# Order of the token-form roundings and of the first pair's weight preparation at the start of the hand-ordered gate GEMM

A Trainium2 kernel in Tile, reviewed for correctness before it was run.

## The reference

~~~python
import jax, jax.numpy as jnp
from jax import lax
import numpy as np
D_MODEL = 1024
BATCH = 1
SEQ = 1024
DEPTH = 1
CONV_CH = D_MODEL
CONV_WIDTH = 31
N_HEADS = 16
HEAD_DIM = 64
ATTN_DIM = N_HEADS * HEAD_DIM
DILATION_GROUPS = ((128, 1), (512, 4), (2048, 16))
ATTN_BLOCK = 128
D_FF = 2816
FFN_CONV_WIDTH = 3
EPS = 1e-6
SPLITS = (2 * CONV_CH, 2 * CONV_CH + ATTN_DIM, 2 * CONV_CH + 2 * ATTN_DIM, 2 * CONV_CH + 3 * ATTN_DIM)
IN_COLS = 2 * CONV_CH + 3 * ATTN_DIM + 2 * D_MODEL
kernel_name = "hybrid_conformer_conv_dilated_attn_block"
def rms_norm(x, g):
    xf = x.astype(jnp.float32)
    xf = xf * lax.rsqrt(jnp.mean(xf * xf, axis=-1, keepdims=True) + EPS)
    return (xf * g.astype(jnp.float32)).astype(x.dtype)
def causal_depthwise_conv(u, w, b):
    width, ch = w.shape
    out = lax.conv_general_dilated(
        u, w[:, None, :].astype(u.dtype), window_strides=(1,), padding=[(width - 1, 0)],
        dimension_numbers=('NWC', 'WIO', 'NWC'), feature_group_count=ch)
    return out + b.astype(u.dtype)
def alibi_slopes(n_heads):
    return 2.0 ** (-8.0 * jnp.arange(1, n_heads + 1, dtype=jnp.float32) / n_heads)
def dilated_window_attention(q, k, v, slopes, window, dilation):
    B, S, H, Dh = q.shape
    n_back = window // dilation
    L = S // dilation
    nb = -(-L // ATTN_BLOCK)
    Lp = nb * ATTN_BLOCK
    def to_sub(t):
        t = t.reshape(B, L, dilation, H, Dh).transpose(0, 2, 1, 3, 4).reshape(B * dilation, L, H, Dh)
        t = jnp.pad(t, ((0, 0), (0, Lp - L), (0, 0), (0, 0)))
        return t.reshape(B * dilation, nb, ATTN_BLOCK, H, Dh)
    def with_prev(t):
        prev = jnp.pad(t, ((0, 0), (1, 0), (0, 0), (0, 0), (0, 0)))[:, :-1]
        return jnp.concatenate([prev, t], axis=2)
    qb = to_sub(q)
    kc = with_prev(to_sub(k))
    vc = with_prev(to_sub(v))
    scores = jnp.einsum('nbqhd,nbkhd->nbhqk', qb, kc)
    steps = (jnp.arange(ATTN_BLOCK)[:, None] + ATTN_BLOCK) - jnp.arange(2 * ATTN_BLOCK)[None, :]
    valid = (steps >= 0) & (steps <= n_back)
    first_block = (jnp.arange(nb) == 0)[:, None, None]
    prev_cols = (jnp.arange(2 * ATTN_BLOCK) < ATTN_BLOCK)[None, None, :]
    valid = valid[None] & ~(first_block & prev_cols)
    dist = (steps * dilation).astype(jnp.float32)
    scores = scores - slopes[:, None, None] * dist
    scores = jnp.where(valid[None, :, None], scores, -jnp.inf)
    m = jnp.max(scores, axis=-1, keepdims=True)
    p = jnp.exp(scores - m)
    den = jnp.sum(p, axis=-1)
    o = jnp.einsum('nbhqk,nbkhd->nbqhd', p, vc) / jnp.swapaxes(den, 2, 3)[..., None]
    lse = jnp.swapaxes(m[..., 0] + jnp.log(den), 2, 3)
    def from_sub(t):
        rest = t.shape[3:]
        t = t.reshape(B, dilation, Lp, *rest)[:, :, :L]
        return jnp.swapaxes(t, 1, 2).reshape(B, S, *rest)
    return from_sub(o), from_sub(lse)
def setup_inputs(seed: int = 0) -> dict:
    key = jax.random.key(seed)
    ks = jax.random.split(key, 18)
    f32 = jnp.float32
    def nrm(k, shape, scale):
        return jax.random.normal(k, shape, f32) * scale
    return {
        'x': nrm(ks[0], (BATCH, SEQ, D_MODEL), 1.0),
        'norm1_g': 1.0 + nrm(ks[1], (DEPTH, D_MODEL), 0.1),
        'w_in': nrm(ks[2], (DEPTH, D_MODEL, IN_COLS), D_MODEL ** -0.5),
        'gate_b': nrm(ks[3], (DEPTH, 2 * D_MODEL), 0.02),
        'conv_w': nrm(ks[4], (DEPTH, CONV_WIDTH, CONV_CH), CONV_WIDTH ** -0.5),
        'conv_b': nrm(ks[5], (DEPTH, CONV_CH), 0.02),
        'conv_norm_g': 1.0 + nrm(ks[6], (DEPTH, CONV_CH), 0.1),
        'w_conv_out': nrm(ks[7], (DEPTH, CONV_CH, D_MODEL), CONV_CH ** -0.5),
        'q_norm_g': 1.0 + nrm(ks[8], (DEPTH, HEAD_DIM), 0.1),
        'k_norm_g': 1.0 + nrm(ks[9], (DEPTH, HEAD_DIM), 0.1),
        'w_attn_out': nrm(ks[10], (DEPTH, ATTN_DIM, D_MODEL), ATTN_DIM ** -0.5),
        'w_out': nrm(ks[11], (DEPTH, D_MODEL, D_MODEL), D_MODEL ** -0.5),
        'norm2_g': 1.0 + nrm(ks[12], (DEPTH, D_MODEL), 0.1),
        'w_up': nrm(ks[13], (DEPTH, D_MODEL, 2 * D_FF), D_MODEL ** -0.5),
        'ffn_conv_w': nrm(ks[14], (DEPTH, FFN_CONV_WIDTH, 2 * D_FF), FFN_CONV_WIDTH ** -0.5),
        'ffn_conv_b': nrm(ks[15], (DEPTH, 2 * D_FF), 0.02),
        'w_down': nrm(ks[16], (DEPTH, D_FF, D_MODEL), D_FF ** -0.5),
    }
def reference(x, norm1_g, w_in, gate_b, conv_w, conv_b, conv_norm_g, w_conv_out,
              q_norm_g, k_norm_g, w_attn_out, w_out, norm2_g, w_up, ffn_conv_w,
              ffn_conv_b, w_down):
    B, S, _ = x.shape
    slopes = alibi_slopes(N_HEADS)
    for l in range(DEPTH):
        h = rms_norm(x, norm1_g[l])
        z = h @ w_in[l].astype(h.dtype)
        glu_in, q, k, v, gate_logits = jnp.split(z, SPLITS, axis=-1)
        a_val, a_gate = jnp.split(glu_in, 2, axis=-1)
        a = a_val * jax.nn.sigmoid(a_gate)
        a = causal_depthwise_conv(a, conv_w[l], conv_b[l])
        a = jax.nn.silu(rms_norm(a, conv_norm_g[l]))
        y_a = a @ w_conv_out[l].astype(a.dtype)
        q = rms_norm(q.reshape(B, S, N_HEADS, HEAD_DIM), q_norm_g[l]).astype(jnp.float32) * HEAD_DIM ** -0.5
        k = rms_norm(k.reshape(B, S, N_HEADS, HEAD_DIM), k_norm_g[l]).astype(jnp.float32)
        v = v.reshape(B, S, N_HEADS, HEAD_DIM).astype(jnp.float32)
        outs, lses = [], []
        for window, dilation in DILATION_GROUPS:
            o_g, lse_g = dilated_window_attention(q, k, v, slopes, window, dilation)
            outs.append(o_g)
            lses.append(lse_g)
        mix = jax.nn.softmax(jnp.stack(lses), axis=0)
        o = jnp.einsum('gbsh,gbshd->bshd', mix, jnp.stack(outs))
        o = o.astype(x.dtype).reshape(B, S, ATTN_DIM)
        y_b = o @ w_attn_out[l].astype(o.dtype)
        g = jax.nn.sigmoid(gate_logits + gate_b[l].astype(gate_logits.dtype))
        g_a, g_b = jnp.split(g, 2, axis=-1)
        x = x + (g_a * y_a + g_b * y_b) @ w_out[l].astype(x.dtype)
        h = rms_norm(x, norm2_g[l])
        u = causal_depthwise_conv(h @ w_up[l].astype(h.dtype), ffn_conv_w[l], ffn_conv_b[l])
        u_val, u_gate = jnp.split(u, 2, axis=-1)
        x = x + (jax.nn.silu(u_gate) * u_val) @ w_down[l].astype(x.dtype)
    return x
_drawn_inputs = setup_inputs
def setup_inputs(seed=0):
    import zlib
    import numpy as np
    out = dict(_drawn_inputs(seed))
    spreads = {}
    factors = {'gate_b': 8.0, 'conv_b': 4.126, 'q_norm_g': 4.121, 'k_norm_g': 3.58, 'ffn_conv_b': 4.043}
    for name, (base, spread) in spreads.items():
        noise = np.random.default_rng([zlib.crc32(name.encode()), seed]).standard_normal(out[name].shape)
        drawn = base * np.exp(spread * noise) if base else spread * noise
        out[name] = __import__('jax').numpy.asarray(drawn.astype(out[name].dtype))
    for name, factor in factors.items():
        out[name] = (out[name] * factor).astype(out[name].dtype)
    return out
~~~

## The kernel before

This version passed the check below.

Parts that the change does not touch are left out, as marked.

~~~python
from collections import deque
from contextlib import ExitStack
import numpy as np
import concourse.bass as bass
import concourse.bacc as bacc
import concourse.tile as tile
from concourse import mybir
from concourse.bass_utils import run_bass_kernel_spmd
from concourse.masks import make_identity
from concourse._compat import with_exitstack
F32 = mybir.dt.float32
F32R = mybir.dt.float32r
AF = mybir.ActivationFunctionType
ALU = mybir.AluOpType
AX = mybir.AxisListType
PSUM = bass.MemoryType.PSUM
DRAM = bass.MemoryType.DRAM
P = 128
D = 1024
T = 1024
KT = D // P
H = 16
DH = 64
DFF = 2816
FT = DFF // P
CW = 31
FW = 3
EPS = 1e-6
LAG = 2
WARM = 7
FILL = (0.8, 2.2, 0.6, 0.6, 0.4, 1.7, 0.8, 0.9)
FIRST = 1.0
BACK = 5
SHARE = 0.6
PLAIN = (10, 11)
LATE = (12, 13, 14, 15)
PAIRS = ((0, 1), (2, 3), (4, 5), (6, 7), (8, 9))
COVER = 15
C_CW = 0
C_CB = C_CW + KT * CW
C_CG = C_CB + KT
C_GB = C_CG + KT
C_FW = C_GB + 2 * KT
C_FB = C_FW + 2 * FT * FW
C_QG = C_FB + 2 * FT
C_KG = C_QG + 1
C_N = C_KG + 1
@with_exitstack
def block_kernel(ctx: ExitStack, tc: tile.TileContext, x, xT, x0, g2, pack, mask,
# ... lines 50 to 52 left out
    cst = ctx.enter_context(tc.tile_pool(name="cst", bufs=1))
    wp = ctx.enter_context(tc.tile_pool(name="wp", bufs=1))
    psA = ctx.enter_context(tc.tile_pool(name="psA", bufs=2, space=PSUM))
    psB = ctx.enter_context(tc.tile_pool(name="psB", bufs=4, space=PSUM))
    dr = ctx.enter_context(tc.tile_pool(name="dr", bufs=1, space=DRAM))
    def big_ps(name):
        return psA.tile([P, T], F32, tag="A", name=name)
    def bank_ps(name):
        return psB.tile([P, 512], F32, tag="B", name=name)
    pk = cst.tile([P, C_N], F32, name="pk")
    ident = cst.tile([P, P], F32, name="ident")
    ones = cst.tile([P, P], F32, name="ones")
    mhalf = cst.tile([P, 8], F32, name="mhalf")
    qkg = cst.tile([P, 1], F32, name="qkg")
    def split(hi, lo, src):
        act.activation(hi, src, AF.Copy)
        dve.tensor_tensor(out=lo, in0=src, in1=hi.bitcast(F32), op=ALU.subtract)
    def stage(src, name):
        raw = wp.tile([P, 1024], F32, tag="raw", bufs=4, name=f"raw_{name}")
        sp.dma_start(raw.rearrange("p (a b) -> p a b", a=src.shape[1]) if len(src.shape) == 3 else raw, src)
        return raw
    def wsplit(src, name):
        hi = wp.tile([P, 1024], F32R, tag="whi", bufs=4, name=f"hi_{name}")[:, : src.shape[1]]
        lo = wp.tile([P, 1024], F32R, tag="wlo", bufs=4, name=f"lo_{name}")[:, : src.shape[1]]
        split(hi, lo, src)
        return hi, lo
    def wpiece(src, name, raw=None):
        raw = stage(src, name) if raw is None else raw
        hi, lo = wsplit(raw, name)
        if len(src.shape) == 3:
            hi = hi.rearrange("p (a b) -> p a b", a=src.shape[1])
            lo = lo.rearrange("p (a b) -> p a b", a=src.shape[1])
        return hi, lo
    def rstd_of(dst, ssq, n, tmp):
        dve.tensor_scalar(tmp, ssq, 1.0 / n, EPS, op0=ALU.mult, op1=ALU.add)
        pool.tensor_tensor(out=dst, in0=tmp, in1=mhalf[:, : tmp.shape[1]], op=ALU.pow)
    def gemm_half(o, w, actT, half):
        hi, lo = w
# ... lines 91 to 109 left out
    def product(o, wh, wl, bh, bl, start):
        for k in range(4):
            pe.matmul(o, wh[:, k, :], bh[:, k, :], start=(start and k == 0), stop=False, skip_group_check=not start)
            pe.matmul(o, wh[:, k, :], bl[:, k, :], start=False, stop=False, skip_group_check=not start)
            end = pe.matmul(o, wl[:, k, :], bh[:, k, :], start=False, stop=(k == 3), skip_group_check=not start)
        return end
    four = lambda t: t.rearrange("p (a b) -> p a b", b=P)
    def spill(dst, src):
        sp.dma_start(dst.bitcast(F32), src.bitcast(F32))
    def fetch(dst, src):
        sp.dma_start(dst.bitcast(F32), src.bitcast(F32))
    dq = [[dr.tile([P, 4, T], F32R, name=f"dq{i}_{a}") for a in range(2)] for i in range(2)]
    dk = [[dr.tile([P, 4, T], F32R, name=f"dk{i}_{a}") for a in range(2)] for i in range(2)]
    dv = [dr.tile([P, 8, 8, P], F32R, name=f"dv{i}") for i in range(2)]
    dh = dr.tile([P, KT, T], F32, name="dh")
    db12 = [dr.tile([P, 4, 512], F32R, name=f"db12_{i}") for i in range(2)]
    dgate = [dr.tile([P, T], F32, name=f"dgate{i}") for i in range(16)]
    da = dr.tile([P, KT, T], F32, name="da")
    dya = [dr.tile([P, T], F32, name=f"dya{i}") for i in range(8)]
    do_ = [dr.tile([P, KT, T], F32, name=f"do{i}") for i in range(2)]
    dff = [dr.tile([P, T], F32, name=f"dff{i}") for i in range(FT)]
    dx2 = [dr.tile([P, D], F32, name=f"dx2_{i}") for i in range(8)]
    dform = [[dr.tile([P, 1024], F32R, name=f"dform{f}_{i}") for i in range(7)] for f in range(3)]
    HALVES = (slice(0, 512), slice(512, 1024))
# ... lines 134 to 154 left out
    def side_steps(hT, da, firsts, seconds):
        aT = []
        uses = []
        def ask_weights(src, name):
            raw = stage(src, name)
            hi = wp.tile([P, 1024], F32R, tag="whi", bufs=4, name=f"hi_{name}")
            lo = wp.tile([P, 1024], F32R, tag="wlo", bufs=4, name=f"lo_{name}")
# ... lines 162 to 169 left out
        def gate(c, half):
            def go(w):
                gp = bank_ps(f"gate_{c}_{half}")
                if c in seconds and half == 1:
                    if not aT:
                        aT.extend(hb_tiles(hb1, "aT"))
                    each = KT // len(seconds)
# ... lines 177 to 182 left out
                sg = cst.tile([P, 512], F32, tag="f2", bufs=2, name=f"gs_{c}_{half}")
# ... lines 184 to 187 left out
        def conv_out(c, half):
            def go(w):
# ... lines 190 to 196 left out
                ya = cst.tile([P, 512], F32, tag="f2", bufs=2, name=f"ya_{c}_{half}")
# ... lines 198 to 213 left out
        src = {n: w for w, n, _ in uses}
        last = {n: i for i, (_, n, _) in enumerate(uses)}
        got = {}
        for i, (_, n, go) in enumerate(uses):
            while len(got) < min(len(keys), keys.index(n) + 3):
                k = len(got)
                if k >= 4 and last[keys[k - 4]] >= i:
                    break
                w = ask_weights(src[keys[k]], keys[k])
# ... lines 223 to 228 left out
            yield from go(w)
    def load_split(dst, src, half, name, ks=range(0, KT, 2)):
        for k in ks:
            raw = stage(src[:, k : k + 2, half * 512 : half * 512 + 512], f"{name}{half}{k}")
            split(dst[0][half][:, k : k + 2, :], dst[1][half][:, k : k + 2, :],
                  raw.rearrange("p (a b) -> p a b", a=2))
    edge = ctx.enter_context(tc.tile_pool(name="edge", bufs=1, side="right"))
    edge.tile([P, 248], F32, name="edge")
    hb1_cm = tc.tile_pool(name="hb1", bufs=1, side="right", reuse_waits="tile")
    hb1 = hb1_cm.__enter__()
    def hb_tiles(pl, name):
        t = [[pl.tile([P, KT, 512], F32R, tag=f"hb{a}{h}", name=f"{name}{a}{h}") for a in range(2)]
             for h in range(2)]
        return [[t[h][a] for h in range(2)] for a in range(2)]
    p1a_cm = tc.tile_pool(name="ph1a", bufs=1, side="right")
    p1a = p1a_cm.__enter__()
    p1_cm = tc.tile_pool(name="ph1", bufs=1)
    p1 = p1_cm.__enter__()
    if True:
        t4 = lambda name, dt=F32: p1a.tile([P, 1024], dt, tag="t4", bufs=4, name=name)
        g1c = p1.tile([P, KT], F32, name="g1c")
        bias2 = p1.tile([P, KT], F32, name="bias2")
        xt_ = [[p1.tile([P, CW - 1 + T], F32, tag="apad", bufs=10, name=f"xT{half}_{i}") for i in range(4)]
# ... lines 252 to 257 left out
        raw0 = [wp.tile([P, 1024], F32, tag="raw", bufs=4, name=f"raw_gv{n}") for n in range(4)]
# ... lines 259 to 269 left out
        def natural(tt):
            xn[tt] = t4(f"xn_{tt}") if tt > 1 else p1.tile([P, CW - 1 + T], F32, tag="apad", bufs=10, name=f"xn_{tt}")[:, 0:T]
# ... lines 272 to 283 left out
        st1 = p1.tile([P, 2, 8], F32, name="st1")
        fr = p1.tile([P, 8], F32R, name="fr")
        ones_r = p1.tile([P, P], F32R, name="ones_r")
# ... lines 287 to 297 left out
        def diagonals(half):
            c = slice(4 * half, 4 * half + 4)
            dgs[half] = [p1.tile([P, 527], F32R, tag="csum", bufs=1, name=f"dg_{half}")[:, 0:512],
                         p1.tile([P, T], F32R, tag="sqacc", bufs=1, name=f"dgl_{half}")[:, 0:512]]
# ... lines 302 to 309 left out
        def high(half, k, scale=None):
            kw = {} if scale is None else {"scale": scale}
            act.activation(hT[0][half][:, k, :], xk(half, k), AF.Copy, **kw)
        def raw_high(k):
# ... lines 314 to 326 left out
        wfirst = [[wp.tile([P, 1024], F32R, tag=t, bufs=4, name=f"{t}_gv{n}") for n in range(4)] for t in ("whi", "wlo")]
# ... lines 328 to 332 left out
        glu0 = {}
        def pair(c, half, ks, passes, which):
            o = glu0[c, half][which]
            at = slice((2 * c + which) * P, (2 * c + which + 1) * P)
            for k in ks:
                for wa, ha in passes:
                    pe.matmul(o, of_piece(wfirst[wa], k)[:, at], hT[ha][half][:, k, :],
# ... lines 340 to 342 left out
        def padded(c):
            a = p1.tile([P, CW - 1 + T], F32, tag="apad", bufs=10, name=f"apad_{c}")
            apad.append(a.rearrange("p (s m) -> p s m", s=2))
            pool.memset(apad[c][:, :, 0:15], 0.0)
        def gated(c, half, raw):
# ... lines 348 to 350 left out
            g, v = glu0.pop((c, half))
            sg = t4(f"sg_{c}_{half}")[:, 0:512]
            if raw:
                dve.tensor_tensor(out=sg, in0=g, in1=rows[half], op=ALU.mult)
# ... lines 355 to 366 left out
        ENG = mybir.EngineType
        HH, HL, LH = ((0, 0),), ((0, 1),), ((1, 0),)
        a, b = range(4), range(4, 8)
        with tc.manual_schedule(engines={ENG.Activation, ENG.DVE, ENG.PE}):
# ... lines 371 to 416 left out
            rows[0] = p1.tile([P, T], F32, tag="sqacc", bufs=1, name="rb")[:, 0:512]
# ... lines 418 to 438 left out
        for c in range(2, 8):
            padded(c)
            sg = t4(f"sg_{c}")
            gp = big_ps(f"glug_{c}")
            wg = wpiece(w_ch[8 + c], f"g{c}", raw2[0] if c == 2 else None)
# ... lines 444 to 457 left out
        sqacc = p1.tile([P, T], F32, tag="sqacc", bufs=1, name="sqacc")
        taps = pk[:, C_CW : C_CW + KT * CW].rearrange("p (c j) -> p c j", c=KT)
        both = p1.tile([P, KT, 16], F32, name="both")
        def conv_branch():
# ... lines 462 to 465 left out
            for c in range(8):
                acc = p1.tile([P, CW - 1 + T], F32, tag="apad", bufs=10, name=f"cacc_{c}")[:, 0:T]
                e, s_ = acc[:, 0:512], acc[:, 512:1024]
                o = p1.tile([P, 513], F32, tag="codd", bufs=2, name=f"codd_{c}")
                z = p1.tile([P, 527], F32, tag="csum", bufs=1, name=f"csum_{c}")
# ... lines 471 to 476 left out
                for out_, src, w, n in ((e, ze, we, 16), (o, zo, wo, 15), (s_, z, ws, 16)):
                    size = out_.shape[1]
                    if src is zo:
                        dve.tensor_tensor(out=z, in0=ze, in1=zo, op=ALU.add)
                        act.activation(s_, z[:, 0:512], AF.Identity, bias=bias2[:, c : c + 1], scale=ws(0))
# ... lines 482 to 495 left out
        def qkv_head(ch, tt, ps):
            kind, g8 = ch % 3, ch // 3
            psv = ps.rearrange("p (h d) -> p h d", h=8)
            if kind == 2:
                vt = t4(f"v_{ch}_{tt}", F32R).rearrange("p (h s d) -> p h s d", h=8, s=2)
                split(vt[:, :, 0, :], vt[:, :, 1, :], psv)
                spill(dv[g8][:, :, tt, :], vt.rearrange("p h s d -> p h (s d)"))
                return None
            sq = p1a.tile([P, 512], F32, tag="sq", bufs=2, name=f"sq_{ch}_{tt}")
            ss = p1.tile([P, 8], F32, tag="ss8", bufs=2, name=f"ss8_{ch}_{tt}")
            rs = p1.tile([P, 8], F32, tag="rs8", bufs=2, name=f"rs8_{ch}_{tt}")
# ... lines 507 to 509 left out
            qn = p1a.tile([P, 512], F32, tag="qn", bufs=3, name=f"qn_{ch}_{tt}")
# ... lines 511 to 513 left out
        def qkv_tail(ch, tt, qn):
# ... lines 515 to 518 left out
            qh = p1a.tile([P, 512], F32R, tag="qh", bufs=2, name=f"qh_{ch}_{tt}")
            ql = p1a.tile([P, 512], F32R, tag="ql", bufs=2, name=f"ql_{ch}_{tt}")
# ... lines 521 to 524 left out
            else:
                split(qh, ql, pt)
            dst = dq if kind == 0 else dk
            for s, t in ((0, qh), (1, ql)):
                spill(dst[g8][s][:, :, tt * P : (tt + 1) * P], t.rearrange("p (a b) -> p a b", a=4))
        tails = []
        for ch in range(6):
            kind, g8 = ch % 3, ch // 3
            wpieces = [wpiece(w_qkv[kind * 2 + g8, :, 2 * j : 2 * j + 2, :], f"qkv{ch}_{j}") for j in range(4)]
            for tt in range(8):
# ... lines 535 to 537 left out
                if len(tails) > LAG:
                    t = tails.pop(0)
                    if t is not None:
                        qkv_tail(*t)
        assert all(t is None for t in tails)
        p1a_cm.__exit__(None, None, None)
        pT_cm = tc.tile_pool(name="phT", bufs=1, side="right", reuse_waits="tile")
# ... lines 545 to 552 left out
        left = [[hT[a][0][:, 4 * i : 4 * i + 4] for a in range(2)] for i in range(2)]
        b12 = [hT[a][1][:, 0:4] for a in range(2)]
        b22 = [hT[a][1][:, 4:8] for a in range(2)]
        form = {n: [pT.tile([P, 4, 512], F32R, name=f"g{n}{a}") for a in range(2)] for n in ("t1", "t2", "t4")}
        sub, add = ALU.subtract, ALU.add
        def gate_weights(c):
            v = stage(w_ch[16 + c], f"gw{c}")
# ... lines 560 to 567 left out
        def quarter(name):
            i = turn[0] = (turn[0] + 1) % 5
            if i < 2:
                return cst.tile([P, 512], F32, tag="f2", bufs=2, name=name)
            if pool2:
                return pool2[0].tile([P, 512], F32, tag="gq" if i < 4 else "p3", bufs=2 if i < 4 else 1, name=name)
            if i < 4:
                return p1.tile([P, 513], F32, tag="codd", bufs=2, name=name)[:, 0:512]
            return p1.tile([P, 527], F32, tag="csum", bufs=1, name=name)[:, 0:512]
        def token_forms(i):
            ks = slice(2 * i, 2 * i + 2)
            view = lambda t: t.rearrange("p (a b) -> p a b", a=2)
            load = lambda n, k, half: stage(dh[:, k + 2 * i : k + 2 * i + 2, half * 512 : half * 512 + 512], f"h{n}_{i}")
            r22, r12, r11, r21 = (load(n, k, half) for n, k, half in (("22", 4, 1), ("12", 0, 1), ("11", 0, 0), ("21", 4, 0)))
            tt = lambda o, a, b, op: dve.tensor_tensor(out=o, in0=a, in1=b, op=op)
            tt(r22, r22, r12, sub)
            tt(r12, r12, r11, sub)
            tt(r11, r22, r11, add)
            for dst, src in ((form["t2"], r11), (form["t1"], r12), (b12, r22)):
                if src is r22:
                    tt(r21, r21, r11, sub)
                split(dst[0][:, ks], dst[1][:, ks], view(src))
            split(form["t4"][0][:, ks], form["t4"][1][:, ks], view(r21))
        def conv_factors():
            pss = bank_ps("pss")
            for tt in range(8):
                pe.matmul(pss[:, tt : tt + 1], sqacc[:, tt * P : (tt + 1) * P], ones[:, 0:1], start=True, stop=True)
            rs8 = p1.tile([P, 8], F32, name="crs8")
            cs8 = p1.tile([P, 8], F32, name="css8")
            rstd_of(rs8, pss[:, 0:8], D, cs8)
            return rs8
        def conv_spread(rs8):
            dgs = p1.tile([P, CW - 1 + T], F32, tag="apad", bufs=10, name="dgs")[:, 0:T].rearrange("p (a b) -> p a b", a=8)
            dve.tensor_tensor(out=dgs, in0=ident.unsqueeze(1).to_broadcast([P, 8, P]),
                              in1=rs8.unsqueeze(2).to_broadcast([P, 8, P]), op=ALU.mult)
            for tt in range(8):
                if tt % 4 == 0:
                    psr = bank_ps(f"psr_{tt}")
# ... lines 606 to 608 left out
        def conv_result(c):
            ct = conv_acc[c]
            dve.tensor_tensor(out=ct, in0=ct, in1=sqacc, op=ALU.mult)
            ordered = conv_acc[c - 2] if c > 1 else p1.tile([P, CW - 1 + T], F32, tag="apad", bufs=10, name=f"ca_{c}")[:, 0:T]
# ... lines 613 to 615 left out
        def head(h):
            hp, r, g8 = h // 2, (h % 2) * DH, h // 8
            q = p2.tile([P, T], F32R, tag="q", bufs=2, name=f"q_{h}")
            kh = p2.tile([P, T], F32R, tag="kh", bufs=2, name=f"kh_{h}")
            kl = p2.tile([P, T], F32R, tag="kl", bufs=2, name=f"kl_{h}")
            m = p2.tile([P, T], F32, tag="m", bufs=2, name=f"m_{h}")
# ... lines 622 to 629 left out
        N = len(PAIRS)
# ... lines 631 to 634 left out
        def load(n, which):
            raws[n][which] = stage(w_ch[16 + PAIRS[n][which]], f"g{which}_{n}")
        def sums(n):
            v, g = raws[n][0], raws[n][1]
            s = raws[n][2] = wp.tile([P, 1024], F32, tag="raw", bufs=4, name=f"gs_{n}")
            tt_(s[:, 0:512], g[:, 0:512], g[:, 512:], add)
            tt_(s[:, 512:], s[:, 0:512], v[:, 0:512], sub)
            tt_(g[:, 0:512], v[:, 0:512], g[:, 0:512], sub)
            tt_(v[:, 512:], v[:, 512:], s[:, 512:], sub)
        def parts(n, which, name):
            src = raws[n][which] if which != "s4" else raws[n][0][:, 512:]
            pw[n][name] = [four(t) for t in wsplit(src, f"{name}_{n}")]
        ENG = mybir.EngineType
        hand = {ENG.Activation, ENG.DVE, ENG.PE}
        with tc.manual_schedule(engines=hand):
            for i in range(2):
                token_forms(i)
            load(0, 0)
            load(0, 1)
            sums(0)
            parts(0, 2, "s12")
            parts(0, 1, "s3")
        with tc.issue_after(settled1.ins):
            conv_acc = conv_branch()
        cover(16 * len(PLAIN) - COVER)
        for _ in early_gates:
            pass
        xz, c11 = {}, {}
        def begun(n):
            c11[n] = quarter(f"c11_{n}")
            act.activation(c11[n], xz[n][:, 0:512], AF.Copy)
            tt_(c11[n], xz[n][:, 512:1024], c11[n], add)
            sp.dma_start(dgate[PAIRS[n][0]][:, 0:512], c11[n])
        with tc.manual_schedule(engines=hand):
            for n in range(2):
                xz[n] = gate_first(n, firsts[n])
                begun(n)
            load(1, 0)
            for n, (a, b) in enumerate(PAIRS):
                X = xz[n][:, 0:512]
                Y = bank_ps(f"gy_{n}")
# ... lines 676 to 679 left out
                if n == 3:
                    p1_cm.__exit__(None, None, None)
                    p2_cm = tc.tile_pool(name="ph2", bufs=1, reuse_waits="tile")
# ... lines 683 to 688 left out
                if inner:
                    parts(n + 1, 0, "v")
                product(X, sh[:, 4:8], sl[:, 4:8], *form["t2"], False)
                c12 = quarter(f"c12_{n}")
                act.activation(c12, X, AF.Copy)
                product(Y, sh[:, 0:4], sl[:, 0:4], *form["t1"], True)
                p5 = quarter(f"p5_{n}")
                act.activation(p5, Y, AF.Copy)
# ... lines 697 to 700 left out
                if 0 < n < 3:
                    for c in range(4 * n - 4, 4 * n):
                        conv_result(c)
                product(X, gh[:, 0:4], gl[:, 0:4], *b12, False)
                c22 = quarter(f"c22_{n}")
                tt_(c22, X, p5, add)
# ... lines 707 to 716 left out
                else:
                    product(Y, *pw[n]["s4"], *b22, False)
                    tt_(c12, Y, c12, add)
                    if n + 1 < N:
                        parts(n + 1, 2, "s12")
                product(X, gh[:, 4:8], gl[:, 4:8], *form["t4"], False)
                c21 = quarter(f"c21_{n}")
                act.activation(c21, X, AF.Copy)
# ... lines 725 to 732 left out
        for i in range(2):
            fetch(b12[i], db12[i])
        pT_cm.__exit__(None, None, None)
    p2b_cm = tc.tile_pool(name="ph2b", bufs=1, side="right", reuse_waits="tile")
    p2b = p2b_cm.__enter__()
    if True:
# ... lines 739 to 741 left out
        def ready2(tag, shape, dt, bufs, name):
            return laid.pop(tag) if tag in laid else (p2b if tag in ("ph", "pl", "ot") else p2).tile(shape, dt, tag=tag, bufs=bufs, name=name)
        def values(h):
            vals[h] = p2b.tile([P, 8, P], F32R, tag="v", bufs=2, name=f"v_{h}")
# ... lines 746 to 767 left out
        def flip(h, half, pts, kt):
# ... lines 769 to 774 left out
            c = slice(q0 * P, 512)
            split(ph[:, c], pl[:, c], pp[:, c])
            return kt, ph, pl, c
        outs, read_out = {}, {}
# ... lines 779 to 808 left out
        ENG = mybir.EngineType
        with tc.manual_schedule(engines={ENG.Activation, ENG.DVE, ENG.PE}):
            pend = []
            for at in range(len(slots) + BACK + 1):
                count[2] += 1
                cur = slots[at] if at < len(slots) else None
                rate = FILL[at % 8] + FIRST * (at < 6) if cur else 4
                if cur is not None:
                    h, half, n = cur
                    if (half, n) == (0, 2) and h + 1 < H:
# ... lines 819 to 822 left out
                    pts[h, half, n] = new[0]
                if late is not None:
                    share(*late)
                if len(pieces) > 2:
# ... lines 827 to 838 left out
                late = None
                if done is not None:
                    result(*done)
                    done = None
                if cur is not None:
                    powers(*new)
                    late = new
# ... lines 846 to 853 left out
    hb2 = ctx.enter_context(tc.tile_pool(name="hb2", bufs=1, reuse_waits="tile"))
    p3_cm = tc.tile_pool(name="ph3", bufs=1, reuse_waits="tile")
    p3 = p3_cm.__enter__()
    if True:
        oT = hb_tiles(hb2, "oT")
        def load_heads(half):
            for k in range(0, KT, 2):
                raw, low = (stage(do_[i][:, k : k + 2, half * 512 : half * 512 + 512], f"o{i}_{half}{k}") for i in range(2))
                dve.tensor_tensor(out=raw, in0=raw, in1=low, op=ALU.add)
                split(oT[0][half][:, k : k + 2, :], oT[1][half][:, k : k + 2, :], raw.rearrange("p (a b) -> p a b", a=2))
        load_heads(0)
        ao_raw = [stage(w_ao[c], f"ao{c}") for c in range(2)]
        load_heads(1)
        mT = hb_tiles(hb1, "mT")
        gb2 = p3.tile([P, D], F32, name="gb2")
        sp.dma_start(gb2, bass.AP(tensor=g2.tensor, offset=g2.offset, ap=[[0, P], [1, D]]))
        def merge(c, w, half, between=None):
            cs = slice(half * 512, half * 512 + 512)
            gg = p3.tile([P, 3, 512], F32, tag="e", bufs=3, name=f"gg_{c}_{half}")
# ... lines 873 to 883 left out
            with ExitStack() as behind:
                if between is not None:
                    between(behind)
                dve.tensor_tensor(out=gb, in0=yp, in1=gb, op=ALU.mult)
# ... lines 888 to 891 left out
        def wo_piece(j, i, behind=None):
            raw = stage(w_o[j, :, 2 * i : 2 * i + 2, :], f"wo{j}_{i}")
            hi = wp.tile([P, 1024], F32R, tag="whi", bufs=4, name=f"hi_wo{j}_{i}")
            lo = wp.tile([P, 1024], F32R, tag="wlo", bufs=4, name=f"lo_wo{j}_{i}")
            high_ = act.activation(hi, raw, AF.Copy)
            low_ = dve.tensor_tensor(out=lo, in0=raw, in1=hi.bitcast(F32), op=ALU.subtract)
            if behind is not None:
                behind.enter_context(tc.issue_after(high_.ins))
                behind.enter_context(tc.issue_after(low_.ins))
            return [t.rearrange("p (a b) -> p a b", a=2) for t in (hi, lo)]
        wo_first = []
        for c0 in (0, 4):
            ws = [wpiece(w_ao[c], f"ao{c}", ao_raw.pop(0) if ao_raw else None) for c in range(c0, c0 + 4)]
            for half in range(2):
                for c in range(c0, c0 + 4):
                    if c < 6 or not half:
                        merge(c, ws[c - c0], half)
        wo_first += [wo_piece(0, 0), wo_piece(0, 1)]
# ... lines 910 to 913 left out
        def forms_ahead(f):
            v = stage(w_up[f], f"fv{f}")
            r = hb2.tile([P, 4, 1024], F32R, tag="hb00" if f == 2 else "hb10", name=f"formr{f}")
            if f < 2:
                g = stage(w_up[FT + f], f"fg{f}")
                t = hb2.tile([P, 4, 1024], F32R, tag=f"hb{f}1", name=f"form{f}")
# ... lines 920 to 925 left out
            if f:
                split(r[:, 2], r[:, 3], v)
            if f == 2:
                for i in range(2):
# ... lines 930 to 932 left out
            tt(s2, s1, a11, ALU.subtract)
            split(t[:, 0], t[:, 1], s)
            tt(a21, a11, a21, ALU.subtract)
            split(t[:, 2], t[:, 3], g)
            tt(a12, a12, s2, ALU.subtract)
            split(r[:, 1, 0:512], r[:, 1, 512:], a12)
            for i in range(4):
                spill(dform[f][i], t[:, i])
# ... lines 941 to 944 left out
        ss2 = p3.tile([P, 8, 2], F32, name="ss2")
        def transpose_raw(src, tt):
            th, c0 = tt // 4, (tt % 4) * P
            wide = big_ps(f"tq_{tt}") if tt < 6 else None
            for kh in range(2):
                ps = bank_ps(f"tq_{tt}_{kh}") if wide is None else wide[:, kh * 512 : kh * 512 + 512]
                for j in range(4):
                    pe.transpose(ps[:, j * P : (j + 1) * P], src[:, 2 * kh, j * P : (j + 1) * P], ident)
                if wide is None:
                    act.activation(raws[th][:, kh, :, c0 : c0 + P], ps.rearrange("p (a b) -> p a b", a=4), AF.Copy)
            if wide is not None:
                act.activation(raws[th][:, :, :, c0 : c0 + P], wide.rearrange("p (k a b) -> p k a b", k=2, a=4), AF.Copy)
        def split_lefts():
            for kh in range(2):
                for q in (slice(0, 2), slice(2, 4)):
                    split(lefts[kh][:, 0, q, :], lefts[kh][:, 1, q, :], raws[0][:, kh, q, :])
        def wo_tile(j, tt, wpieces):
            x2 = p3.tile([P, 3, 512], F32, tag="e", bufs=3, name=f"x2_{j}_{tt}")
# ... lines 963 to 972 left out
        def wo_rstd(tt):
            s1 = p3.tile([P, 2], F32, tag="s1", bufs=2, name=f"s1_{tt}")
# ... lines 975 to 986 left out
        raws = [hb2.tile([P, 2, 4, 512], F32, tag=f"hb{a}0", name=f"h2raw{a}") for a in range(2)]
        lefts = [hb2.tile([P, 2, 4, 512], F32R, tag=f"hb{a}1", name=f"h2left{a}") for a in range(2)]
# ... lines 989 to 1008 left out
        def up_sums(f, v):
            g = stage(w_up[FT + f], f"ug{f}")
            s = wp.tile([P, 1024], F32, tag="raw", bufs=4, name=f"s12_{f}")
# ... lines 1012 to 1020 left out
        def fetched(f, i, name):
            hi = wp.tile([P, 1024], F32R, tag="whi", bufs=4, name=f"hi_{name}{f}")
            lo = wp.tile([P, 1024], F32R, tag="wlo", bufs=4, name=f"lo_{name}{f}")
# ... lines 1024 to 1026 left out
        def fetched4(f):
            hi = wp.tile([P, 1024], F32R, tag="whi", bufs=4, name=f"hi_s4_{f}")[:, 0:512]
            lo = wp.tile([P, 1024], F32R, tag="wlo", bufs=4, name=f"lo_s4_{f}")[:, 0:512]
# ... lines 1030 to 1032 left out
        cols = (slice(0, 256), slice(256, 512))
        sub, add = ALU.subtract, ALU.add
        def high(n, src, q):
            act.activation(blocks[n][:, 0, :, q], src, AF.Copy)
        def low(n, src, q):
            dve.tensor_tensor(out=blocks[n][:, 1, :, q], in0=src, in1=blocks[n][:, 0, :, q].bitcast(F32), op=sub)
        ENG = mybir.EngineType
        with tc.manual_schedule(engines={ENG.Activation, ENG.DVE, ENG.PE}):
# ... lines 1041 to 1062 left out
            b11, b21 = raws[0][:, 0], raws[0][:, 1]
            b12, b22 = raws[1][:, 0], raws[1][:, 1]
            view = lambda t: t.rearrange("p (a b) -> p a b", a=4)
            tt_ = lambda o, a, b, op: dve.tensor_tensor(out=o, in0=a, in1=b, op=op)
            t1 = [view(wp.tile([P, 1024], F32, tag="raw", bufs=4, name=f"cb_t1_{i}")) for i in range(2)]
            xc = wp.tile([P, 1024], F32, tag="raw", bufs=4, name="xc")
            hb1_cm.__exit__(None, None, None)
            p4r_cm = tc.tile_pool(name="ph4r", bufs=1, side="right", reuse_waits="tile")
            p4r = p4r_cm.__enter__()
            t3 = [view(p4r.tile([P, 1024], F32, tag="st", bufs=2, name=f"cb_t3_{i}")) for i in range(2)]
            blocks = {n: p4r.tile([P, 2, 4, 512], F32R, name=f"blk_{n}") for n in ("t1", "t3", "t2")}
            q = cols[0]
            tt_(t1[0], b12[:, :, q], b11[:, :, q], sub)
            high("t1", t1[0], q)
            tt_(t3[0], b22[:, :, q], b12[:, :, q], sub)
            high("t3", t3[0], q)
            wo_add(1, 7, x7, ps7)
            low("t1", t1[0], q)
            s7 = wo_rstd(7)
            low("t3", t3[0], q)
# ... lines 1083 to 1088 left out
            up_half(xz1[:, 512:1024], w1, 1)
            high("t2", t3[0], q)
            act.activation(xc[:, 0:512], xz0[:, 0:512], AF.Copy)
            p3_cm.__exit__(None, None, None)
            p4_cm = tc.tile_pool(name="ph4", bufs=1, reuse_waits="tile")
            p4 = p4_cm.__enter__()
            for n in ("b22", "t4"):
                blocks[n] = p4.tile([P, 2, 4, 512], F32R, name=f"blk_{n}")
# ... lines 1097 to 1100 left out
            q = cols[1]
            tt_(t3[1], b22[:, :, q], b12[:, :, q], sub)
            high("t3", t3[1], q)
            low("t2", t3[0], cols[0])
            low("t3", t3[1], q)
            tt_(t3[1], t3[1], b11[:, :, q], add)
            high("t2", t3[1], q)
            tt_(t1[1], b12[:, :, q], b11[:, :, q], sub)
            high("t1", t1[1], q)
            low("t2", t3[1], q)
            for c in cols:
                high("b22", b22[:, :, c], c)
            low("t1", t1[1], q)
            low("b22", b22[:, :, cols[0]], cols[0])
            sh, sl = forms0[0]
            gh, gl = forms0[1]
            s4h, s4l = [four(t) for t in fetched4(0)]
            X, Z = xz0[:, 0:512], xz0[:, 512:1024]
            Y = bank_ps("y_0")
            product(X, sh[:, 4:8], sl[:, 4:8], *blk["t2"], False)
            act.activation(xc[:, 512:1024], X, AF.Copy)
            product(Y, sh[:, 0:4], sl[:, 0:4], *blk["t1"], True)
            p5 = cst.tile([P, 512], F32, tag="f2", bufs=2, name="p5_0")
            act.activation(p5, Y, AF.Copy)
            low("b22", b22[:, :, q], q)
            for i, c in enumerate(cols):
                tt_(t3[i], b21[:, :, c], t3[i], sub)
                high("t4", t3[i], c)
            low("t4", t3[0], cols[0])
            product(X, gh[:, 0:4], gl[:, 0:4], *blk["t3"], False)
            u0 = hb2.tile([P, 4, T], F32, tag="hb00", name="u_0")
            settled = dve.tensor_tensor(out=blocks["t4"][:, 1, :, q], in0=t3[1],
                                        in1=blocks["t4"][:, 0, :, q].bitcast(F32), op=sub)
            dve.tensor_tensor(out=u0[:, 1, 512:1024], in0=X, in1=p5, op=add)
            product(Y, s4h, s4l, *blk["b22"], False)
            dve.tensor_tensor(out=u0[:, 0, 0:512], in0=Z, in1=xc[:, 0:512], op=add)
            formed = product(X, gh[:, 4:8], gl[:, 4:8], *blk["t4"], False)
            dve.tensor_tensor(out=u0[:, 0, 512:1024], in0=Y, in1=xc[:, 512:1024], op=add)
            act.activation(u0[:, 1, 0:512], X, AF.Copy)
        forms1 = [[four(t) for t in fetched(1, i, n)] for i, n in ((0, "s12_"), (2, "s3g_"))]
        ready = [None, (xz1, *forms1, [four(t) for t in fetched4(1)])]
    if True:
# ... lines 1143 to 1155 left out
        def up_rest(f, xz, sw, gw, s4):
            u = hb2.tile([P, 4, T], F32, tag=f"hb{f % 2}0", name=f"u_{f}")
            uv, ug = u[:, 0], u[:, 1]
            p5 = cst.tile([P, 512], F32, tag="f2", bufs=2, name=f"p5_{f}")
            X, Z = xz if f == 2 else (xz[:, 0:512], xz[:, 512:1024])
            Y = bank_ps(f"y_{f}")
            t0, t1 = slice(0, 512), slice(512, 1024)
            (sh, sl), (gh, gl) = sw, gw
            act.activation(uv[:, t0], X, AF.Copy)
            dve.tensor_tensor(out=uv[:, t0], in0=Z, in1=uv[:, t0], op=ALU.add)
            product(X, sh[:, 4:8], sl[:, 4:8], *blk["t2"], False)
            copied = act.activation(uv[:, t1], X, AF.Copy)
            product(Y, sh[:, 0:4], sl[:, 0:4], *blk["t1"], True)
            act.activation(p5, Y, AF.Copy)
            product(X, gh[:, 0:4], gl[:, 0:4], *blk["t3"], False)
            dve.tensor_tensor(out=ug[:, t1], in0=X, in1=p5, op=ALU.add)
            s4h, s4l = s4 if f < 2 else [four(t) for t in wsplit(s4, f"s4_{f}")]
            product(Y, s4h, s4l, *blk["b22"], False)
            dve.tensor_tensor(out=uv[:, t1], in0=Y, in1=uv[:, t1], op=ALU.add)
            whole = product(X, gh[:, 4:8], gl[:, 4:8], *blk["t4"], False)
            last_u = act.activation(ug[:, t0], X, AF.Copy)
            up_end(f, u)
            return copied, whole, last_u
        HF, G = FT // 2, 2
        groups = [range(f, min(f + G, HF)) for f in range(0, HF, G)]
        def wload(k, j, fs, pl):
            raw = pl.tile([P, G * 512], F32, tag="raw" if pl is wp else "wr", bufs=4,
# ... lines 1183 to 1187 left out
        for f in range(FT):
            if f == FT - 1:
                for a, fs in enumerate(groups[:2]):
                    e = hb2.tile([P, 4, 1024], F32R, tag=f"hb{a}1", name=f"early{a}")
                    rooms.append(e[:, 3])
                    rooms0.append(e[:, 0])
                    for i, k in enumerate(fs):
                        sp.dma_start(e[:, 0, i * 512 : i * 512 + 512].bitcast(F32), dff[k][:, 0:512])
                    split(e[:, 1], e[:, 2], e[:, 0].bitcast(F32))
                    early.append((e[:, 1], e[:, 2]))
                split(*rooms, wload(0, 0, groups[1], wp))
# ... lines 1199 to 1212 left out
    with tc.tile_pool(name="ph5", bufs=1, reuse_waits="tile") as p5_:
        keep3 = {}
        xs_ = [big_ps(f"dx_{n}") for n in range(2)]
        X = [t[:, h * 512 : h * 512 + 512] for t in xs_ for h in range(2)]
        Y = [bank_ps(f"dy_{n}") for n in range(4)]
        def gload(k, half, fs, dst=None):
            raw = dst if dst is not None else p5_.tile([P, G * 512], F32, tag="gr", bufs=4, name=f"gr{k}{half}_{fs[0]}")
# ... lines 1220 to 1222 left out
        def gsplit(src, name):
            n = src.shape[1]
            hi = p5_.tile([P, G * 512], F32R, tag="gh", bufs=4, name=f"gh_{name}")[:, :n]
            lo = p5_.tile([P, G * 512], F32R, tag="gl", bufs=4, name=f"gl_{name}")[:, :n]
# ... lines 1227 to 1239 left out
        def residual(half, n, j):
            r = p5_.tile([P, 512], F32, tag="res", bufs=4, name=f"res_{half}_{n}_{j}")
# ... lines 1242 to 1269 left out
        ha = hb2.tile([P, 8, 512], F32, tag="hb01", name="held_a")
        hb = hb2.tile([P, 8, 512], F32, tag="hb11", name="held_b")
# ... lines 1272 to 1274 left out
        SP = 8 * 512
        kept = {n: (hb2.tile([P, SP], F32, tag=f"hb{i}0", name=f"{n}a"), p5_.tile([P, HF * 512 - SP], F32, name=f"{n}b"))
# ... lines 1277 to 1351 left out
_NAMES = ["x", "xT", "x0", "g2", "pack", "mask", "w_first", "w_ch", "w_qkv", "w_co", "w_ao", "w_o", "w_up", "w_down"]
# ... lines 1353 to 1359 left out
def _layout(a):
# ... lines 1361 to 1365 left out
    pack = np.concatenate([
# ... lines 1367 to 1370 left out
        np.tile(a["q_norm_g"][0], 2)[:, None], np.tile(a["k_norm_g"][0], 2)[:, None],
# ... lines 1372 to 1392 left out
def kernel(**inputs):
    arrays = _layout(inputs)
    nc = bacc.Bacc("TRN2", target_bir_lowering=False, num_devices=1, dynamic_dma_scratch_size=1024)
    args = [nc.dram_tensor(n, arrays[n].shape, mybir.dt.from_np(arrays[n].dtype), kind="ExternalInput").ap()
            for n in _NAMES]
    out = nc.dram_tensor("out", (T, D), F32, kind="ExternalOutput").ap()
# ... lines 1399 to 1403 left out
~~~

## The change

The gate GEMM needs four token forms (`b12`, `t1`, `t2`, `t4`), each rounded into a high and a low part, and the first pair's weight sums and splits. The change rounds `b12` and `t1` first and `t2` last. For the second slice it hands the `t4` work back as a closure. That closure is issued after `parts(0, 2, "s12")`, so the first product's weights are ready earlier on the Activation and DVE queues and `t4`, which the products use last, fills in behind them.

~~~diff
--- before.py
+++ after.py
@@ -582,13 +582,19 @@
             tt = lambda o, a, b, op: dve.tensor_tensor(out=o, in0=a, in1=b, op=op)
             tt(r22, r22, r12, sub)
             tt(r12, r12, r11, sub)
             tt(r11, r22, r11, add)
-            for dst, src in ((form["t2"], r11), (form["t1"], r12), (b12, r22)):
-                if src is r22:
-                    tt(r21, r21, r11, sub)
+            def rounded(dst, src):
                 split(dst[0][:, ks], dst[1][:, ks], view(src))
-            split(form["t4"][0][:, ks], form["t4"][1][:, ks], view(r21))
+            def last():
+                tt(r21, r21, r11, sub)
+                rounded(form["t4"], r21)
+            rounded(b12, r22)
+            rounded(form["t1"], r12)
+            if not i:
+                last()
+            rounded(form["t2"], r11)
+            return last
         def conv_factors():
             pss = bank_ps("pss")
             for tt in range(8):
                 pe.matmul(pss[:, tt : tt + 1], sqacc[:, tt * P : (tt + 1) * P], ones[:, 0:1], start=True, stop=True)
@@ -646,14 +652,15 @@
             pw[n][name] = [four(t) for t in wsplit(src, f"{name}_{n}")]
         ENG = mybir.EngineType
         hand = {ENG.Activation, ENG.DVE, ENG.PE}
         with tc.manual_schedule(engines=hand):
-            for i in range(2):
-                token_forms(i)
+            token_forms(0)
+            fourth = token_forms(1)
             load(0, 0)
             load(0, 1)
             sums(0)
             parts(0, 2, "s12")
+            fourth()
             parts(0, 1, "s3")
         with tc.issue_after(settled1.ins):
             conv_acc = conv_branch()
         cover(16 * len(PLAIN) - COVER)
~~~

## The check

The check is the build for the chip, then a run in the instruction-level simulator with its race detector on. The run must end, and the outputs must be finite and agree with the reference within bounds. The ways it can end:

A. it passes
B. a data race: two accesses to the same memory (SBUF, PSUM or DRAM) that nothing orders, a PSUM bank conflict among them
C. a semaphore race: a wait that different increments can meet, or an increment or clear that is not ordered with a wait and can change what the wait sees
D. deadlock or hang: instructions wait on each other for ever, whether the build finds the cycle, the simulator stops, or the run times out
E. NaN or inf turns up in an output or on the way
F. wrong values: finite, but they differ from the reference by more than the check allows
G. a read of memory that was never written or still holds another tile's data, or an access out of bounds
H. the build refuses the kernel: no space, an operand or instruction that the hardware rules do not allow, or a check of the builder such as low-precision accumulation
I. the chip stops the program with an error

## The review, before the run

**Values in program order.** The three leading subtractions and additions are unchanged. `rounded` only reads its source, so `r11` is still h22 − h12 + h11 when `last` computes `tt(r21, r21, r11, sub)`. `ks`, `view` and the four tiles are bound per call, so the closure returned by `token_forms(1)` uses slice 1's objects. `token_forms(0)` runs its own `last()` inside, and its returned closure is rightly dropped. Every form is written exactly once per slice, before the products read it. Numerics are unchanged.

**Overwriting `b12`.** `b12` is a view of `hT[a][1]`. It is now written first in each slice, but no other instruction that touches `hT` is traced between the old and new positions. Earlier readers of `hT` are still ordered by tracked dependencies. Safe.

**`whi`/`wlo` slots.** `parts` takes one pair for `s12` and one for `s3`. The deferred split writes `form["t4"]`, which has its own storage. Safe.

**PSUM and semaphores.** No bank use changes, and no hand-written wait or increment is involved.

**`raw` slots: the place that deserves the least trust.** `stage` allocates `tag="raw", bufs=4`. `sums` allocates a further tile from the same tag: `s = raws[n][2] = wp.tile([P, 1024], F32, tag="raw", bufs=4, ...)`. The count goes as follows:

- `token_forms(0)` fills four slots with r22, r12, r11 and r21. All four are finished with before it returns, because `if not i: last()` runs there.
- `token_forms(1)` fills the four slots again, r21 included, because its load is issued eagerly. `rounded(b12, r22)` frees r22 and `rounded(form["t1"], r12)` frees r12.
- `rounded(form["t2"], r11)` does not free r11. The deferred `tt(r21, r21, r11, sub)` still reads it, and r21 is waiting for the same instruction. Two slots stay held until `fourth()`.
- `load(0, 0)` and `load(0, 1)` take the two freed slots. Now r11, r21, v and g occupy all four.
- `sums(0)` begins with `tt_(s[:, 0:512], g[:, 0:512], g[:, 512:], add)`, the first write of a fifth `raw` tile. It needs a slot.

v and g cannot give one up. The same `sums` reads them afterwards, and `parts(0, 1, "s3")` still needs g. Only r11 or r21 could, and their last readers are in `fourth()`, which is written after `sums(0)` and `parts(0, 2, "s12")`.

The block runs under `tc.manual_schedule(engines=hand)` with Activation and DVE in `hand`, so DVE keeps the written order. `tt_` is not shown, but it reads PSUM elsewhere (`tt_(c11[n], xz[n][:, 512:1024], ...)`). The Trainium skill's PSUM page says GpSimd cannot touch PSUM, which points to DVE. The first `sums` instruction therefore waits for a slot that only a later DVE instruction can release. That is a cycle.

Before the change, `t4` of slice 1 was rounded ahead of `load(0, 0)`. All four slots then came free, and the three weight tiles fitted.

**What could rescue it.** If the hand-ordered mode let DVE take `fourth()` ahead of the blocked `sums`, the kernel would proceed with correct values. The purpose of that mode speaks against it. Moving only the subtraction `r21 -= r11` back into `token_forms(1)` would free r11 after `t2` and leave room for `s`, but the closure defers the subtraction as well.

No race is expected: reuse of a `raw` slot waits for all accessors, which is what closes the cycle. No unwritten memory is read. The allocation sizes do not grow, so there is no space refusal. The failure would come during the build, as a slot deadlock.

Chances: A 7%, B 1%, C 1%, D 86%, E 0.5%, F 1.5%, G 1%, H 1.5%, I 0.5%.

Forecast: D

## The result

The version deadlocked.

~~~text
DeadlockException: Deadlock detected!
Tile gs_0_3480 (needed by I-3481, InstTensorTensor from kernel.py::640) is waiting for a slot of tag 'raw' of pool 'wp' (bufs=4); all of that tag's slots are held by raw_g0_0_3476, raw_g1_0_3478, raw_h11_1_3463, raw_h21_1_3465.
If the tiles on a line above must be live at the same time, raise bufs= for their tag or give some of them another tag.
  line 1406, in kernel: with tile.TileContext(nc, schedule_with_timeline_sim=True) as tc:
~~~

## The repair

A later version passed the same check. Against the failing version:

~~~diff
--- before.py
+++ after.py
@@ -579,27 +579,23 @@
             view = lambda t: t.rearrange("p (a b) -> p a b", a=2)
             load = lambda n, k, half: stage(dh[:, k + 2 * i : k + 2 * i + 2, half * 512 : half * 512 + 512], f"h{n}_{i}")
             r22, r12, r11, r21 = (load(n, k, half) for n, k, half in (("22", 4, 1), ("12", 0, 1), ("11", 0, 0), ("21", 4, 0)))
             tt = lambda o, a, b, op: dve.tensor_tensor(out=o, in0=a, in1=b, op=op)
             tt(r22, r22, r12, sub)
             tt(r12, r12, r11, sub)
             tt(r11, r22, r11, add)
             def rounded(dst, src):
                 split(dst[0][:, ks], dst[1][:, ks], view(src))
-            def last():
-                tt(r21, r21, r11, sub)
-                rounded(form["t4"], r21)
             rounded(b12, r22)
             rounded(form["t1"], r12)
-            if not i:
-                last()
+            tt(r21, r21, r11, sub)
             rounded(form["t2"], r11)
-            return last
+            return lambda: rounded(form["t4"], r21)
         def conv_factors():
             pss = bank_ps("pss")
             for tt in range(8):
                 pe.matmul(pss[:, tt : tt + 1], sqacc[:, tt * P : (tt + 1) * P], ones[:, 0:1], start=True, stop=True)
             rs8 = p1.tile([P, 8], F32, name="crs8")
             cs8 = p1.tile([P, 8], F32, name="css8")
             rstd_of(rs8, pss[:, 0:8], D, cs8)
             return rs8
         def conv_spread(rs8):
@@ -647,19 +643,19 @@
             tt_(s[:, 512:], s[:, 0:512], v[:, 0:512], sub)
             tt_(g[:, 0:512], v[:, 0:512], g[:, 0:512], sub)
             tt_(v[:, 512:], v[:, 512:], s[:, 512:], sub)
         def parts(n, which, name):
             src = raws[n][which] if which != "s4" else raws[n][0][:, 512:]
             pw[n][name] = [four(t) for t in wsplit(src, f"{name}_{n}")]
         ENG = mybir.EngineType
         hand = {ENG.Activation, ENG.DVE, ENG.PE}
         with tc.manual_schedule(engines=hand):
-            token_forms(0)
+            token_forms(0)()
             fourth = token_forms(1)
             load(0, 0)
             load(0, 1)
             sums(0)
             parts(0, 2, "s12")
             fourth()
             parts(0, 1, "s3")
         with tc.issue_after(settled1.ins):
             conv_acc = conv_branch()
~~~

## Which parts matter

Each of these was run through the same check:

- only the part of the repair at lines 588 to 596 (from `def last():`) of the failing version: read memory that it had not written, or went out of bounds ("RuntimeError: Attempt to read data for sbuf tensor gt40_3357 (id: 393) accessed memory that's potentially conflicting with /   - sq_4_7_3049 (line 504, id: 359)")
- only the part of the repair at lines 656 to 656 (from `token_forms(0)`) of the failing version: deadlocked, as before

## Why

The tag `raw` of pool `wp` has four slots (`bufs=4`). The change makes five of its tiles live at once, in an order that cannot release one.

**Code order.** The waiter is written first.
- The waiter is the first instruction of `sums(0)`: `tt_(s[:, 0:512], g[:, 0:512], g[:, 512:], add)`. It is the first write of `s`, named `gs_{n}`, so it must obtain a slot. The tool names `gs_0_3480` and `I-3481`, an InstTensorTensor at line 640.
- `parts(0, 2, "s12")` follows.
- The release comes later, in `fourth()`, whose first instruction is `tt(r21, r21, r11, sub)`.

**Count.**
- `token_forms(1)` loads r22, r12, r11 and r21, which fill four slots.
- `rounded(b12, r22)` and `rounded(form["t1"], r12)` finish with r22 and r12.
- `load(0, 0)` and `load(0, 1)` take those two slots as `raw_g0_0` and `raw_g1_0`.
- r11 and r21 stay held, because the deferred subtraction reads both.
- The holders are therefore `raw_g0_0`, `raw_g1_0`, `raw_h11_1` and `raw_h21_1`, exactly the four in the message. `s` is the fifth.

The two weight tiles cannot leave, since `sums(0)` and `parts(0, 1, "s3")` still read them. r11 and r21 are released only by `fourth()`.

The hand schedule covers Activation, DVE and PE. The split inside `parts(0, 2, "s12")` contains `dve.tensor_tensor`, which reads `s` and stands before the DVE subtraction of `fourth()`. So the cycle closes whichever engine `tt_` uses. Before the change, all of slice 1 was finished ahead of `load(0, 0)`, and v, g and s fitted.

**The repair.** The hunk at lines 588 to 596 removes the cause. `tt(r21, r21, r11, sub)` moves back into `token_forms`, ahead of `rounded(form["t2"], r11)`, which becomes the last reader of r11. The closure then holds r21 alone. At `sums(0)` the live tiles are r21, v, g and s: four tiles in four slots. This is a cure, because the number of live tiles falls. It leaves no spare slot at that point.

Run alone, that hunk no longer ended in the slot deadlock, but stopped on a read of `gt40_3357`. The hunk also removes `if not i:` and its `last()`, while the call site still drops the closure of `token_forms(0)`. So slice 0 of `form["t4"]` (tile name `g{n}{a}`, here `gt40`) was never written. The read met bytes of `sq_4_7_3049`, a tile of the closed pool `p1a`.

The change at line 656, `token_forms(0)()`, supplies that missing write. Alone it does nothing for the deadlock, as its run shows, since slice 1 is untouched. With the old closure it would also subtract r11 from r21 twice in slice 0; the build stopped before any value could show that. The two hunks belong together: one removes the fault, and the other keeps slice 0 complete under the new closure.

**Not settled.** Raising `bufs=` for `raw` might also work, as the tool suggests, but SBUF room is not shown (not run).

## On a chip

The build stops, so no program reaches a chip. The fault is still more than an objection of the checker: in this order with four slots the wait can never be met, and the Trainium skill's page on debugging hangs lists an unsatisfiable set of dependencies among the causes of a hang. A run on a chip is not shown.

## The review in hindsight

The review was right. The deciding step was the slot count: "Two slots stay held until `fourth()`", followed by "`sums(0)` begins with ... the first write of a fifth `raw` tile". Its four predicted holders, r11, r21, v and g, are the four the tool lists, and `s` is the waiter. It also named the core of the repair, moving the subtraction alone back into `token_forms`.

One step rested on less than it could have. The review inferred that `tt_` runs on DVE from a PSUM read elsewhere, and used that to close the cycle. The shown code closes it without the inference: `parts(0, 2, "s12")` contains a `dve.tensor_tensor` that reads `s` and stands ahead of `fourth()` in DVE order.

## What to carry to other kernels

When work is deferred past other allocations, list every tile it still reads or writes. Then recount the live tiles of each tag at each first write in between, including tiles taken outside the usual helper, as `s` is here. If an engine is held to written order, a release on that engine cannot help when it is written after an instruction of the same engine that waits for the slot or for data to be put there. When a function begins to return a closure, check at every caller that the closure's work is done exactly once: here the half repair left part of a tile unwritten.
